# Two-layer transformer encoder with attention, a dense FFN and a routed MoE

A Trainium2 kernel in Tile, and a series of changes to it. Each change is traced through the code, then its result is given.

The kernel runs `dense()` for the attention layers and the dense FFN, then `moe()`, which sends each of 256 tokens to two of eight experts. Weights stream through `nc.sync.dma_start` into raw F32 buffers, and `issue_split` has ScalarE and VectorE turn them into high and low F32R parts, which `mm3` multiplies in three TensorE matmuls accumulated in PSUM. The expert work is a Python list `plan` of 17 segments; for each one `tc.If` on a token count picks a "two", "one", 64 or 32 mode, and `combine` adds the results into `h`. In the last segment `finish` and `store` handle four blocks of 256 columns and send them to `out`. Semaphores come from tracked tile accesses, and tiles of one tag share that tag's slots, each held until the last accessor of its tile is done.

## The inputs

The reference program's inputs, by name, type and shape:

~~~text
x: float32 [1, 256, 1024]
mem: float32 [1, 256, 1024]
g_attn: float32 [2, 1024]
w_in: float32 [2, 1024, 2560]
g_qk_na: float32 [2, 2, 64]
rpb_na: float32 [2, 6, 15, 31]
g_qk_dil: float32 [2, 2, 64]
g_mem: float32 [2, 1024]
w_mem_kv: float32 [2, 1024, 512]
g_qk_mem: float32 [2, 2, 64]
g_out: float32 [2, 1024]
w_out: float32 [2, 1024, 1024]
g_ffn: float32 [2, 1024]
w_gate_dense: float32 [1, 1024, 2816]
w_up_dense: float32 [1, 1024, 2816]
w_down_dense: float32 [1, 2816, 1024]
w_router: float32 [1, 1024, 8]
w_gate_moe: float32 [1, 8, 1024, 3584]
w_up_moe: float32 [1, 8, 1024, 3584]
w_down_moe: float32 [1, 8, 3584, 1024]
~~~

## The kernel

This version passes the check below. Parts that the changes do not touch are left out, as marked.

~~~python
import math
from contextlib import ExitStack
import concourse.bass as bass
import concourse.tile as tile
from concourse import mybir
from concourse._compat import with_exitstack
F32 = mybir.dt.float32
F32R = mybir.dt.float32r
BF16 = mybir.dt.bfloat16
I32 = mybir.dt.int32
AF = mybir.ActivationFunctionType
ALU = mybir.AluOpType
AX = mybir.AxisListType
D = 1024
T = 256
KT = D // 128
NT = T // 128
HD = 64
H_NA, H_DIL, H_MEM = 6, 6, 4
W_NA, W_DIL, W_MEM = H_NA * HD, H_DIL * HD, H_MEM * HD
GRID_W = 64
ROWS = T // GRID_W
NA_KH, NA_KW = 8, 16
RPB_H, RPB_W = 2 * NA_KH - 1, 2 * NA_KW - 1
DFF = 2816
NE = 8
DFE = 3584
EPS = 1e-6
CAP = 128
NEG = -1e30
C_ID, C_MADD, C_ROPE, C_LNC = 0, 128, 192, 448
C_IOTA = C_LNC + 2 * T
C_LT, C_NUM, C_ROWS, C_TRI, C_END = C_IOTA + 128, C_IOTA + 192, C_IOTA + 200, C_IOTA + 206, C_IOTA + 334
@with_exitstack
def encoder_kernel(ctx: ExitStack, tc: tile.TileContext, a: dict, consts: bass.AP, out: bass.AP):
    nc = tc.nc
    PSUM = bass.MemoryType.PSUM
    SPL, AHEAD = 3, 2
    const = ctx.enter_context(tc.tile_pool(name="const", bufs=1, reuse_waits="tile"))
    h = const.tile([128, NT, D], F32, name="h")
    cs = const.tile([128, 128], F32, name="cs")
    ones = const.tile([128, 1], F32, name="ones")
    gt = const.tile([128, 72], F32, name="gt")
    gq8 = const.tile([128, 8], F32, name="gq8")
# ... lines 45 to 47 left out
    G_ATTN, G_MEM, G_OUT, G_FFN, G_NA, G_QM = 0, 16, 32, 48, 64, 68
    groups = []
    raws = [const.tile([128, 2048], F32, name=f"raw{i}") for i in range(3)]
    his = [const.tile([128, 2048], F32R, name=f"whi{i}", tag=f"whi{i}") for i in range(SPL)]
    los = [const.tile([128, 2048], F32R, name=f"wlo{i}", tag=f"wlo{i}") for i in range(SPL)]
# ... lines 53 to 55 left out
    def wmat(ap, c0, n, kk=4):
        v = ap.rearrange("(k p) n -> p k n", p=128)
        return [v[:, i:i + kk, c0:c0 + n] for i in range(0, KT, kk)]
    def wrows(ap, k0, k1):
        v = ap.rearrange("(k p) n -> p k n", p=128)
        return [v[:, i:min(i + 2, k1), :] for i in range(k0, k1, 2)]
    def shaped(t, g):
        return t[:, :g.shape[1] * g.shape[2]].rearrange("p (a b) -> p a b", a=g.shape[1])
    def load(dst, src):
        with tc.issue_after(sent[0]) if sent and sent[0] else ExitStack():
            dma = nc.sync.dma_start(dst, src)
        if sent:
            sent[0] = dma.ins
    def halves(t):
        return [t[:, :1024], t[:, 1024:]]
# ... lines 71 to 84 left out
    def issue_split(engine=None):
        i = pos_["split"]
        t = raw.pop(i)
        g = groups[i]
        slot = (his[i % SPL], los[i % SPL]) if i < n_dense else slots[(i - n_dense) % len(slots)]
        hi, lo = (shaped(x, g) for x in slot)
        pieces = 2 if i < n_dense else 1
        w = g.shape[1] * g.shape[2] // pieces
        for c in range(pieces):
            x, xh, xl = (v[:, c * w:(c + 1) * w] for v in (t, *slot))
            nc.scalar.activation(xh, x, AF.Copy)
            (engine or nc.vector).tensor_tensor(xl, x, xh.bitcast(F32), op=ALU.subtract)
        spl[i] = (hi, lo)
        pos_["split"] += 1
        if any(t is x for x in once) and pos_["dma"] + len(free) >= n_dense + ONCE:
            pass
        elif i < pos_["end"]:
            (whole if i < n_dense else free).append(t)
            fill()
        else:
            raw[i] = t
    def next_group(ahead=None):
        i = pos_["use"]
        if ahead is None:
            ahead = AHEAD if i < n_dense else len(slots) - 1
        while pos_["split"] < min(len(groups), i + 1 + ahead, pos_["most"]):
            issue_split()
        pos_["use"] += 1
        return spl.pop(i)
    def more_raw(tag):
        if tag == "u":
            t = const.tile([128, 4096], F32, name="rawu", tag="u")
            whole.extend([t[:, :2048], t[:, 2048:]])
        else:
            whole.extend(const.tile([128, 2048], F32, name=f"raw{tag}{i}", tag=f"{tag}{i}") for i in range(2))
        fill()
    def released(i):
        free.append(raw.pop(i))
        fill()
    O_DIL, O_MEM = 3 * W_NA, 3 * W_NA + 3 * W_DIL
# ... lines 125 to 160 left out
    NCH = DFE // 512
    groups += expert_groups(0, list(range(NCH)))
    def mm3(ps, xs, ws, start, stop):
        (xh, xl), (wh, wl) = xs, ws
        nc.tensor.matmul(ps, xh, wh, start=start, stop=False)
        nc.tensor.matmul(ps, xh, wl, start=False, stop=False)
        return nc.tensor.matmul(ps, xl, wh, start=False, stop=stop).ins
    def rsqrt(pool, dst, src, scale, n):
        shape = [128] + (n if isinstance(n, list) else [n])
        xv, y, t = (pool.tile(shape, F32, name=f"rs_{v}{math.prod(shape)}", tag=f"rs_{v}", bufs=2) for v in "xyt")
        E = nc.vector
# ... lines 172 to 177 left out
    def row_rstd(pool, dst, src):
        ss = pool.tile([128, NT, 2], F32, name="ss", bufs=2)
        for part in range(4):
            last = square(pool.tile([128, D // 2], F32, name="junk"), ss, src, part)
        rstd_of(pool, dst, ss)
        return last
    def square(junk, ss, src, part):
        q, t = divmod(part, NT)
        return nc.scalar.activation(junk, src[:, t, q * 512:q * 512 + 512], AF.Square, accum_out=ss[:, t, q:q + 1]).ins
    def rstd_of(pool, dst, ss):
        nc.vector.tensor_tensor(ss[:, :, 0], ss[:, :, 0], ss[:, :, 1], op=ALU.add)
        rsqrt(pool, dst, ss[:, :, 0], 1.0 / D, NT)
    def gcol(base, l, k):
        return gt[:, base + 8 * l + k:base + 8 * l + k + 1]
    def dense():
        st = ExitStack()
        with st:
            dp = st.enter_context(tc.tile_pool(name="dense", bufs=1))
            psum = st.enter_context(tc.tile_pool(name="densep", bufs=1, space=PSUM))
            cd = dp.tile([128, C_IOTA - C_MADD], F32, name="cd")
            mh1 = const.tile([128, KT, T], F32R, name="mh1", tag="m0")
            ml1 = const.tile([128, KT, T], F32R, name="ml1", tag="m1")
            vm = [dp.tile([128, NT, W_MEM], F32, name=f"vm{l}") for l in range(2)]
            kmT = [dp.tile([128, 2, T], F32, name=f"kmT{l}") for l in range(2)]
            rs_m = dp.tile([128, NT], F32, name="rs_m")
# ... lines 203 to 207 left out
            warm = dp.tile([128, 1], F32, name="warm")
            nc.scalar.activation(warm, ones, AF.Exp)
            def bank(tag, bufs):
                return psum.tile([128, 512], F32, name=tag, tag=tag, bufs=bufs)
            def acc():
                return bank("acc", 3)
            def sbank():
                return bank("s", 2)
            def tr():
                return bank("tr", 2)
# ... lines 218 to 241 left out
            def head_norm(pool, src, n, between=None):
                v = src.rearrange("p t (h d) -> p t h d", d=HD)
                sq = pool.tile([128, NT, 6, HD], F32, name="hn_sq", tag="hn", bufs=2)[:, :, :n]
                ss = pool.tile([128, NT, 6], F32, name="hn_ss", bufs=2)[:, :, :n]
                rs = pool.tile([128, NT, 6], F32, name="hn_rs", bufs=2)[:, :, :n]
# ... lines 247 to 252 left out
            def to_heads(dst, src, c0, scale):
                pt = tr()
                for t in range(NT):
                    nc.tensor.transpose(pt[:, t * 128:(t + 1) * 128], src[:, t, c0:c0 + 128], ident)
                if scale is None:
                    nc.scalar.activation(dst, pt[:, :T], AF.Copy)
                else:
                    nc.scalar.activation(dst, pt[:, :T], AF.Copy, scale=scale)
            def halves_of_heads(pool, src, c0, scale, n):
# ... lines 262 to 264 left out
                if n is None:
                    hi, lo = (pool.tile([128, T], F32R, name=f"q{i}", bufs=2) for i in "hl")
                else:
                    both = pool.tile([128, 2, T], F32R, name="kk", tag=n)
# ... lines 269 to 277 left out
            def mem_keys(pool, l, xh, xl):
                km = pool.tile([128, NT, W_MEM], F32, name="km", tag="q_mem")
                def done(t, ps):
                    nc.scalar.activation(km[:, t, :], ps[:, :W_MEM], AF.Copy, scale=rs_m[:, t:t + 1])
                project(xh, xl, W_MEM, done)
                head_norm(pool, km, H_MEM)
                return km
            def mem_turn(l, km):
                for j in range(2):
                    to_heads(kmT[l][:, j, :], km, j * 128, gt[:, G_QM + 2 * l + 1:G_QM + 2 * l + 2])
            def mem_values(l, xh, xl):
                def done(t, ps):
                    nc.scalar.activation(vm[l][:, t, :], ps[:, :W_MEM], AF.Copy, scale=rs_m[:, t:t + 1])
                return project(xh, xl, W_MEM, done)
            def attention_layer(l):
                with ExitStack() as sa:
                    ap = sa.enter_context(tc.tile_pool(name=f"attn{l}", bufs=1, reuse_waits="tile"))
                    wk = ap
                    u = const.tile([128, KT, 2, T], F32R, name="u", tag="u")
                    uh, ul = u[:, :, 0, :], u[:, :, 1, :]
                    qk_dil = ap.tile([128, NT, 2 * W_DIL], F32, name="qk_dil")
                    qk_na = ap.tile([128, NT, 2 * W_NA], F32, name="qk_na")
                    v_dil = ap.tile([128, NT, W_DIL], F32, name="v_dil")
                    v_na = ap.tile([128, NT, W_NA], F32, name="v_na")
                    qmT = ap.tile([128, 2, T], F32, name="qmT")
                    rope = ap.tile([128, 2, NT, 2, HD], F32, name="rope")
                    gdil = ap.tile([128, 2, HD], F32, name="gdil")
                    rs_u = ap.tile([128, NT], F32, name="rs_u")
                    if l == 0:
                        mt = ap.tile([128, NT, D], F32, name="mt", tag="bias")
                        mh = ap.tile([128, KT, T], F32R, name="mh", tag="oh")
                        ml = ap.tile([128, KT, T], F32R, name="ml", tag="ol")
                        grow = ap.tile([72, 128], F32, name="grow", tag="sq", bufs=3)
# ... lines 311 to 332 left out
                    win = [ap.tile([128, H_NA // 2, span], F32, name=f"win{i}", tag=f"win{i}") for i in range(2)]
# ... lines 334 to 350 left out
                    bias = ap.tile([128, H_NA, 2 + ROWS, GRID_W], F32, name="bias", tag="bias")
# ... lines 352 to 361 left out
                    oh = ap.tile([128, KT, T], F32R, name="oh", tag="oh")
                    ol = ap.tile([128, KT, T], F32R, name="ol", tag="ol")
                    rs_o = ap.tile([128, 3, NT], F32, name="rs_o")
                    sqs = {}
                    def pair(j, q, k, scales=(None, None)):
                        return [halves_of_heads(wk, src, c0 + j * 128, sc, n)
                                for src, c0, sc, n in ((*q, scales[0], None), (*k, scales[1], f"win{j % 2}"))]
                    def attend(grp, pr, qT, kT, v, biases):
                        po, pTs = bank("o", 1), []
                        for j in range(2):
# ... lines 372 to 380 left out
                            mn = wk.tile([128, NT], F32, name="mn", bufs=4)
                            ls = wk.tile([128, NT], F32, name="ls", bufs=4)
                            p = wk.tile([128, NT, T], F32, name="p", bufs=3)
# ... lines 384 to 406 left out
                            pT = wk.tile([128, NT, T], F32, name="pT", bufs=2)
# ... lines 408 to 415 left out
                        sq = wk.tile([128, T], F32, name="sq", tag="sq", bufs=3)
# ... lines 417 to 424 left out
                    def group_rstd(grp, width):
                        pss = bank("o", 1)
                        for t in range(NT):
                            nc.tensor.matmul(pss[:, t:t + 1], sqs[grp][:, t * 128:(t + 1) * 128], ones,
                                             start=True, stop=True)
                        rsqrt(wk, rs_o[:, grp, :], pss[:, :NT], 1.0 / width, NT)
# ... lines 431 to 446 left out
                    def cols(dst, c0, n):
                        def done(t, ps):
                            nc.scalar.activation(dst[:, t, c0:c0 + n], ps[:, :n], AF.Copy, scale=rs_u[:, t:t + 1])
                        project(uh, ul, n, done)
                    def na_bias(hd):
                        return [bias[:, hd, 2 - 2 * t:2 - 2 * t + ROWS].rearrange("p a b -> p (a b)")
                                for t in range(NT)]
                    def dil_bias(hd):
                        return [lnc[:, t, :] for t in range(NT)]
                    for s in range(2):
                        cols(qk_dil, s * W_DIL, W_DIL)
                        x = qk_dil.rearrange("p t (s h d) -> p t s h d", s=2, d=HD)[:, :, s]
                        def turned():
                            t1 = wk.tile([128, NT, H_DIL, HD], F32, name="rp1", tag="hn", bufs=2)
                            rb = [rope[:, s, :, i, None, :].to_broadcast([128, NT, H_DIL, HD]) for i in range(2)]
                            nc.gpsimd.tensor_tensor(t1, x, rb[1], op=ALU.mult)
                            nc.vector.tensor_tensor(x, x, rb[0], op=ALU.mult)
                            hf = HD // 2
                            nc.vector.tensor_tensor(x[..., :hf], x[..., :hf], t1[..., hf:], op=ALU.add)
                            nc.vector.tensor_tensor(x[..., hf:], x[..., hf:], t1[..., :hf], op=ALU.add)
# ... lines 467 to 478 left out
                    q_mem = ap.tile([128, NT, W_MEM], F32, name="q_mem", tag="q_mem")
# ... lines 480 to 503 left out
            def dense_ffn():
                with ExitStack() as sf:
                    fp = sf.enter_context(tc.tile_pool(name="ffn", bufs=1, reuse_waits="tile"))
                    NF = DFF // 128
                    u = const.tile([128, KT, 2, T], F32R, name="u", tag="u")
                    uh, ul = u[:, :, 0, :], u[:, :, 1, :]
                    rs = fp.tile([128, NT], F32, name="rs")
# ... lines 511 to 513 left out
                    hTh = fp.tile([128, NF, T], F32R, name="hTh", tag="hTh")
                    hTl = fp.tile([128, NF, T], F32R, name="hTl", tag="hTl")
                    rsb = fp.tile([128, T], F32, name="rsb")
                    def turned_project(name):
                        wh, wl = next_group()
                        b = fp.tile([128, 2, T], F32, name="b", bufs=2)
                        d = fp.tile([128, 2, T], F32, name=name, bufs=2)
# ... lines 521 to 529 left out
                    rows = fp.tile([128, NT, 128], F32, name="rows")
# ... lines 531 to 533 left out
                    def gated(sg):
                        nc.vector.tensor_tensor(sg, sg, rb, op=ALU.mult)
                        nc.scalar.activation(sg, sg, AF.Silu)
                        nc.gpsimd.tensor_tensor(sg, sg, rb, op=ALU.mult)
# ... lines 538 to 572 left out
    def moe():
        with ExitStack() as st:
            mp = st.enter_context(tc.tile_pool(name="moe", bufs=1, reuse_waits="tile"))
            psum = st.enter_context(tc.tile_pool(name="moep", bufs=1, space=PSUM, reuse_waits="tile"))
            for i in range(RAW_MOE):
                whole.append(mp.tile([128, 2048], F32, name=f"rawm{i}"))
# ... lines 579 to 583 left out
            slots.append(halves(const.tile([128, 2048], F32R, name="wlast", tag=f"whi{b}")))
            def tr():
                return psum.tile([128, 512], F32, name="tr", bufs=2)
            def cb():
                return psum.tile([128, 512], F32, name="cb", bufs=2)
            ss = mp.tile([128, NT, 2], F32, name="ss")
            rs = mp.tile([128, NT], F32, name="rs")
            cm = mp.tile([128, C_TRI - C_IOTA], F32, name="cm")
            load(cm, consts[:, C_IOTA:C_TRI])
            tri = mp.tile([128, 128], F32, name="tri", tag="th", bufs=2)
            load(tri, consts[:, C_TRI:])
            hg = mp.tile([128, NT, D], F32, name="hg")
            gf = a["g_ffn"][1]
            load(hg[:, 1, :], bass.AP(tensor=gf.tensor, offset=gf.offset, ap=[[0, 128], [1, D]]))
            wr = mp.tile([128, KT, 32], F32, name="wr", tag="sg", bufs=2)
            padded = nc.gpsimd.memset(wr, 0.0)
            load(wr[:, :, :NE], a["w_router"][0].rearrange("(k p) e -> p k e", p=128))
            acc = mp.tile([128, 2048], F32, name="once")
            more = [mp.tile([128, 1024], F32, name="rawh"), *halves(acc)]
            once.extend(more[1:])
            phTs = [mp.tile([128, T], F32R, name=f"phT{i}") for i in range(3)]
            more += [mp.tile([128, 1024], F32, name="before", tag=v) for v in LATER]
# ... lines 606 to 612 left out
            whole.append(const.tile([128, 2048], F32, name="rawlast", tag=f"wlo{b}"))
            fill()
            junk = mp.tile([128, 512], F32, name="junk", tag="th", bufs=2)
# ... lines 616 to 621 left out
            hTs = [mp.tile([128, 4, T], F32, name=f"hT{i}", tag=f"x2{i}") for i in range(2)]
            more = psum.tile([128, 2, 512], F32, name="y", bufs=1)
# ... lines 624 to 635 left out
            pl = psum.tile([128, 512], F32, name="gu", bufs=2)
# ... lines 637 to 639 left out
            lgT = mp.tile([128, T], F32, name="lgT", tag="ph")
            def busy(ins, n, v=hTs[0][:, 0, :]):
                idle = psum.tile([128, 2, 512], F32, name="y", bufs=1)
                with tc.issue_after(ins):
                    for _ in range(n):
                        nc.tensor.matmul(idle[:, 0, :T], v[:, :128], v, start=True, stop=True)
# ... lines 646 to 649 left out
            lg = mp.tile([128, NT, NE], F32, name="lg")
# ... lines 651 to 655 left out
            first = mp.tile([128, NT, NE], F32, name="first")
            rank0 = mp.tile([128, NT], F32, name="rank0")
            selb0 = mp.tile([128, NT], BF16, name="selb0")
# ... lines 659 to 662 left out
            trib = mp.tile([128, 128], BF16, name="trib", tag="sg", bufs=2)
            oneb = mp.tile([128, 128], BF16, name="oneb", tag="tl", bufs=2)
            nc.vector.tensor_copy(trib, tri)
            nc.vector.memset(oneb, 1.0)
            def places(sel, n):
                pp = tr()
                nc.tensor.matmul(pp[:, 0:n], trib, sel[0], start=True, stop=True)
                nc.tensor.matmul(pp[:, n:2 * n], trib, sel[1], start=True, stop=False)
                nc.tensor.matmul(pp[:, n:2 * n], oneb, sel[0], start=False, stop=True)
                nc.tensor.matmul(pp[:, 2 * n:3 * n], oneb, sel[0], start=True, stop=False)
                return pp, nc.tensor.matmul(pp[:, 2 * n:3 * n], oneb, sel[1], start=False, stop=True)
            pp, placed = places([selb0[:, t:t + 1] for t in range(NT)], 1)
            busy(placed.ins, 1)
            pos0 = mp.tile([128, NT], F32, name="pos0")
            nc.vector.tensor_tensor(pos0, rank0, pp[:, :NT], op=ALU.add)
            regs = mp.tile([128, 2 * NE], I32, name="regs")
            nc.vector.tensor_copy(regs[:, 0:1], pp[:, NT:NT + 1])
            def places_of(i):
                return [mp.tile([128, KT, CAP], F32R, name=f"x{i}{j}", tag=f"x{i}{j}") for j in range(2)]
            xs = [places_of(0), None, places_of(2)]
            posS = mp.tile([128, NT, NE], F32, name="posS")
            gateS = mp.tile([128, NT, NE], F32, name="gateS")
            def one_hot(col, io, w=CAP):
                ph = mp.tile([128, NT, CAP], F32, name="ph", tag="ph")
                shape = [128, NT, CAP // w, w]
                nc.vector.tensor_tensor(ph.rearrange("p t (a b) -> p t a b", b=w),
                                        io[:, None, None, :w].to_broadcast(shape),
                                        (pos if col == 0 else posS)[:, :, col:col + 1, None].to_broadcast(shape),
                                        op=ALU.is_equal)
                return ph
            def turn_hot(ph, dst):
                pt = tr()
                for t in range(NT):
                    nc.tensor.transpose(pt[:, t * 128:(t + 1) * 128], ph[:, t, :], ident)
                nc.scalar.activation(dst, pt[:, :T], AF.Copy)
            def gather(col, first, slot, bank, between=None):
                io = cm[:, :128]
                if first:
                    io = mp.tile([128, 128], F32, name="io2", tag="eqm")
                    nc.vector.tensor_scalar(io, cm[:, :128], float(first), None, op0=ALU.add)
                at = pos0[:, :, None] if col == 0 else posS[:, :, col:col + 1]
                ph = mp.tile([128, NT, CAP], F32, name="ph", tag="ph")
# ... lines 705 to 708 left out
                for q in range(2):
                    px = bank().rearrange("p (k c) -> p k c", k=4)
                    for k in range(4):
                        kk = q * 4 + k
                        for t in range(NT):
                            nc.tensor.matmul(px[:, k, :], hg[:, t, kk * 128:(kk + 1) * 128], ph[:, t, :],
                                             start=t == 0, stop=t == NT - 1)
                    if between and q == 0:
                        got = between(last.ins)
                    d = xh[:, q * 4:q * 4 + 4, :]
# ... lines 719 to 723 left out
            m1 = mp.tile([128, NT], F32, name="m1")
            gtm = mp.tile([128, NT, NE, NE], F32, name="gtm")
            eqm = mp.tile([128, NT, NE, NE], F32, name="eqm")
            rank = mp.tile([128, NT, NE], F32, name="rank")
            sel = mp.tile([128, NT, NE], F32, name="sel")
            selb = mp.tile([128, NT, NE], BF16, name="selb")
# ... lines 730 to 732 left out
            def choices(ins):
                with tc.issue_after(ins):
                    nc.vector.tensor_tensor(gtm, lj, li, op=ALU.is_gt)
                    nc.vector.tensor_tensor(eqm, lj, li, op=ALU.is_equal)
                    nc.vector.tensor_tensor(eqm, eqm, lt[:, None].to_broadcast([128, NT, NE, NE]), op=ALU.mult)
                    nc.vector.tensor_tensor(gtm, gtm, eqm, op=ALU.add)
                    nc.vector.reduce_sum(rank, gtm, axis=AX.X)
                    nc.vector.tensor_scalar(selb, rank, 1.5, None, op0=ALU.is_lt)
                    nc.vector.tensor_scalar(sel, rank, 1.5, None, op0=ALU.is_lt)
                    nc.vector.reduce_max(m1, lg, axis=AX.X)
                return places([selb[:, t, :] for t in range(NT)], NE)[0]
            pp = gather(0, 0, 0, cb, choices)
            pos = mp.tile([128, NT, NE], F32, name="pos")
            nc.vector.scalar_tensor_tensor(pos.rearrange("p t e -> p (t e)"), sel.rearrange("p t e -> p (t e)"),
                                           -1024.0, pp[:, :2 * NE], op0=ALU.mult, op1=ALU.add)
            cnt = mp.tile([128, NE], F32, name="cnt")
            nc.vector.tensor_copy(cnt, pp[:, 2 * NE:3 * NE])
            gate = mp.tile([128, NT, NE], F32, name="gate")
            gs = mp.tile([128, NT], F32, name="gs")
            nc.vector.tensor_tensor(gate, lg, m1[:, :, None].to_broadcast([128, NT, NE]), op=ALU.subtract)
            for t in range(NT):
                last = nc.scalar.activation(gate[:, t, :], gate[:, t, :], AF.Exp, scale=rs[:, t:t + 1])
            with tc.issue_after(last.ins):
                nc.scalar.activation(m1[:, 0:1], ones, AF.Silu)
            nc.vector.tensor_tensor(gate, gate, sel, op=ALU.mult)
            nc.vector.reduce_sum(gs, gate, axis=AX.X)
            nc.vector.reciprocal(gs, gs)
            nc.vector.tensor_tensor(gate, gate, gs[:, :, None].to_broadcast([128, NT, NE]), op=ALU.mult)
            parts = []
            def spare(slot):
                return [v.rearrange("p k c -> p (k c)").rearrange("p (q n) -> p q n", q=2) for v in xs[slot]]
            def take(y, to=parts):
                yh, yl = to
                for q in range(2):
                    nc.scalar.activation(yh[:, q, :], y[q], AF.Copy)
                for q in range(2):
                    nc.vector.tensor_tensor(yl[:, q, :], y[q], yh[:, q, :].bitcast(F32), op=ALU.subtract)
            def combine(col, slot, bank, of=parts):
                yh, yl = of
                for q in range(2):
                    for t in range(NT):
                        pc = bank()
                        ts = slice(t * 128, t * 128 + 128)
                        pq = phTs[slot][:, ts]
                        nc.tensor.matmul(pc, pq, yh[:, q, :], start=True, stop=False)
                        nc.tensor.matmul(pc, pq, yl[:, q, :], start=False, stop=True)
                        hv = h[:, t, q * 512:q * 512 + 512]
                        nc.vector.scalar_tensor_tensor(hv, pc, gateS[:, t, col:col + 1], hv, op0=ALU.mult, op1=ALU.add)
            ov = out.rearrange("b (t p) d -> p (b t) d", p=128)
            ends = []
            def finish(c, y, ins):
                v = mp.tile([128, 256], F32, name="zc", tag=f"x{c // 2 * 2}{c % 2}")
                nc.scalar.activation(v, y, AF.Copy)
                ends.append((c, v))
                with tc.issue_after(ins):
                    if c:
                        store(*ends.pop(0))
                    if c == 3:
                        store(*ends.pop(0))
            def store(c, v):
                col, slot = plan[-1][0][:2]
                for t in range(NT):
                    pv = (tr if c % 2 else cb)()[:, :256]
                    nc.tensor.matmul(pv, phTs[slot][:, t * 128:t * 128 + 128].bitcast(F32), v, start=True, stop=True)
                    hv = h[:, t, c * 256:c * 256 + 256]
                    nc.vector.scalar_tensor_tensor(hv, pv, gateS[:, t, col:col + 1], hv, op0=ALU.mult, op1=ALU.add)
                    nc.sync.dma_start(ov[:, t, c * 256:c * 256 + 256], hv)
            yacc = [once[i].rearrange("p (q n) -> p q n", q=2) for i in range(2)]
            def segment(seg, mode, before, after):
                pos_["end"] = pos_["use"] + 12 * len(seg[2])
                if isinstance(mode, int):
                    small_segment(seg, mode, before, after)
                else:
                    for i in range(pos_["use"], pos_["split"]):
                        if i in raw:
                            released(i)
                    split_segment(seg, mode, before, after)
                while pos_["split"] < min(len(groups), pos_["end"] + len(slots) - 1):
                    issue_split()
                assert pos_["use"] == pos_["end"]
            def small_segment(seg, w, before, after):
                col, slot, chunks, _ = seg
                ng = 128 // w
                n = 1024 // ng
                xr = mp.tile([128, KT, 64], F32, name="xr", tag="tl", bufs=2)[:, :, :w]
                for q in range(2):
                    ks = slice(q * 4, q * 4 + 4)
                    nc.gpsimd.tensor_tensor(xr[:, ks, :], xs[slot][0][:, ks, :w].bitcast(F32),
                                            xs[slot][1][:, ks, :w].bitcast(F32), op=ALU.add)
                last_of_all = seg is plan[-1][0]
                rows = [cm[:, 198 + ng + j:199 + ng + j] for j in range(ng)]
                y = psum.tile([128, 2, 512], F32, name="y", bufs=1)[:, 0, :n]
                for i in range(pos_["use"], pos_["split"]):
                    spl.pop(i)
                def take_raw(many):
                    i = pos_["use"]
                    pos_["use"] += many
                    return list(range(i, i + many)), [shaped(raw[j], groups[j]) for j in range(i, i + many)]
                def gate_up(warm):
                    ps = psum.tile([128, 512], F32, name="gu", bufs=2)[:, :n]
                    for ks in ([0, 1], [2, 3], [4, 5], [6, 7]) if paired[col] else ([0, 1, 2, 3, 4, 5, 6, 7],):
                        taken, v = take_raw(len(ks))
                        half = len(ks) // 2
                        for k in ks:
                            for j in range(ng):
                                m, c0 = j * n // 512, j * n % 512
                                done = nc.tensor.matmul(ps[j * w:j * w + w, :], xr[:, k, :],
                                                 v[m * half + (k - ks[0]) // 2][:, k % 2, c0:c0 + n],
                                                 start=k == 0, stop=k == KT - 1)
                            if k % 2 and len(ks) == KT:
                                released(taken.pop(0))
                        for i in taken:
                            released(i)
                        if warm and ks[-1] < KT - 1:
                            busy(done.ins, 2, hg[:, 0, :T])
                    t = mp.tile([128, 512], F32, name="sg", bufs=2)[:, :n]
                    nc.scalar.copy(t, ps)
                    return t
                def turn(t):
                    nf = n // 128
                    pt = tr().rearrange("p (f c) -> p f c", f=4)[:, :nf, :]
                    for f in range(nf):
                        nc.tensor.transpose(pt[:, f, :], t[:, f * 128:(f + 1) * 128], ident)
                    s = mp.tile([128, 4, 64], F32, name="hs", tag="th", bufs=2)[:, :nf, :]
                    nc.scalar.activation(s, pt[:, :, :64], AF.Silu)
                    nc.vector.tensor_tensor(s, pt[:, :, 64:], s, op=ALU.mult)
                    return [s[:, f % nf, f // nf * w:f // nf * w + w] for f in range(4)]
                def down_columns(s):
                    for c in range(4):
                        taken, v = take_raw(1)
                        z = psum.tile([128, 512], F32, name="gu", bufs=2)[:, :256]
# ... lines 864 to 868 left out
                def take_parts():
                    hi, lo = ([v.rearrange("p q c -> p (q c)")[:, j * n:j * n + n] for j in range(ng)] for v in parts)
                    for j in range(ng):
                        nc.scalar.activation(hi[j], y, AF.Copy, scale=rows[j])
                    for j in range(ng):
                        nc.vector.scalar_tensor_tensor(lo[j], y, rows[j], hi[j].bitcast(F32), op0=ALU.mult,
                                                       op1=ALU.subtract)
                def down(s, first, last):
                    for f in range(4):
                        taken, v = take_raw(1)
                        for j in range(ng):
                            nc.tensor.matmul(y[j * w:j * w + w, :], s[f], v[0][:, 0, j * n:j * n + n],
                                             start=first and f == 0, stop=last and f == 3)
                        released(taken[0])
                s = None
# ... lines 884 to 907 left out
            def result():
                y = psum.tile([128, 2, 512], F32, name="y", bufs=1)
                return [y[:, q, :] for q in range(2)]
            def split_segment(seg, mode, before, after):
# ... lines 912 to 921 left out
                def turn(hc):
# ... lines 923 to 925 left out
                    th = mp.tile([128, 4, 128], F32R, name="th", bufs=2)
                    tl = mp.tile([128, 4, 128], F32R, name="tl", bufs=2)
# ... lines 928 to 930 left out
                def gate_up():
                    hcs = [mp.tile([128, 512], F32, name="sg", bufs=2) for _ in tiles]
                    ps = {}
                    def part(m, kg, i, w):
                        if i == 0 and kg == 0:
                            ps[m] = [psum.tile([128, 512], F32, name="gu", bufs=2) for _ in tiles]
# ... lines 937 to 961 left out
                def down(ths, first, last):
                    for f in range(4):
                        wh, wl = next_group()
                        for i, (th, tl) in enumerate(ths):
                            for q in range(2):
                                sl = slice(q * 512, q * 512 + 512)
                                mm3(y[i][q], (th[:, f, :], tl[:, f, :]), (wh[:, 0, sl], wl[:, 0, sl]),
                                    first and f == 0, last and f == 3)
                ths = None
                for c in chunks:
                    if last_of_all and c == chunks[-1]:
                        down(ths, c == chunks[1], True)
                        take(y[0])
                    hcs = gate_up()
                    for col_, slot_, v in before[chunks.index(c):][:1]:
                        if v:
                            take(v)
                        combine(col_, slot_, bank)
                    if c == 0 and col != 1:
                        turn_hot(one_hot(col, cm[:, :128]), phTs[slot])
                    if last_of_all and c == chunks[-1]:
                        combine(col, slot, bank)
                    elif ths is not None:
                        down(ths, c == chunks[1], False)
                    ths = hcs if mode == "two" and len(chunks) == 1 else [turn(hc) for hc in hcs]
                    if c == chunks[-1]:
                        for g in after:
                            gather(*g, bank)
                if last_of_all:
                    for c in range(4):
                        wh, wl = next_group()
                        zc = psum.tile([128, 512], F32, name="gu", bufs=2)[:, :256]
                        (th, tl), = ths
                        for f in range(4):
                            last = mm3(zc, (th[:, f, :], tl[:, f, :]), (wh[:, f, :], wl[:, f, :]), f == 0, f == 3)
                        finish(c, zc, last)
                    return
                down(ths, len(chunks) == 1, True)
                for i in reversed(range(len(tiles))):
                    v = y[i]
                    if col == 1:
                        for q in range(2):
                            if chunks[0] == 0:
                                nc.vector.tensor_copy(yacc[i][:, q, :], y[i][q])
                            else:
                                nc.vector.tensor_tensor(yacc[i][:, q, :], y[i][q], yacc[i][:, q, :], op=ALU.add)
                        v = [yacc[i][:, q, :] for q in range(2)]
                    if i and col != 1:
                        take(v, spare(slot))
                        combine(col, other, bank, spare(slot))
                    elif final and not i and col:
                        take(v)
                if final and col == 1 and mode == "one":
                    nc.vector.memset(yacc[1], 0.0)
            n0 = nc.values_load(regs[0:1, 0:1], min_val=0, max_val=T)
            paired = {c: c >= 4 for c in range(NE)}
            pos_["most"] = 1 << 30
            while pos_["split"] < pos_["use"] + len(slots) - 1:
                issue_split()
            nc.vector.memset(cnt[:, 0:1], 4.0 * T)
            num = cm[:, 192:200]
            rk = mp.tile([128, NE], F32, name="rk")
            perm = mp.tile([128, NE, NE], F32, name="perm", tag="sg", bufs=2)
            srt = mp.tile([128, NT, NE, NE], F32, name="srt", tag="gtm")
            tie = mp.tile([128, NE, NE], F32, name="tie", tag="eqm")
# ... lines 1027 to 1030 left out
            nc.vector.tensor_tensor(tie, tie, lt, op=ALU.mult)
            nc.vector.tensor_tensor(perm, perm, tie, op=ALU.add)
            nc.vector.reduce_sum(rk, perm, axis=AX.X)
            nc.vector.tensor_tensor(perm, num[:, :, None].to_broadcast([128, NE, NE]),
                                    rk[:, None, :].to_broadcast([128, NE, NE]), op=ALU.is_equal)
            for i, v in enumerate((num, cnt)):
                nc.vector.tensor_tensor(tie, perm, v[:, None, :].to_broadcast([128, NE, NE]), op=ALU.mult)
                nc.vector.reduce_sum(rk, tie, axis=AX.X)
                nc.vector.tensor_copy(regs[:, 1 + 7 * i:8 + 7 * i], rk[:, 1:])
            for dst, v in ((posS, pos), (gateS, gate)):
                nc.vector.tensor_tensor(srt, perm[:, None].to_broadcast([128, NT, NE, NE]),
                                        v[:, :, None, :].to_broadcast([128, NT, NE, NE]), op=ALU.mult)
                nc.vector.reduce_sum(dst, srt, axis=AX.X)
            every = list(range(NCH))
            ids = nc.values_load_multi_w_load_instructions(regs[0:1, 1:8], engines=[mybir.EngineType.SP],
                                                           min_val=0, max_val=NE - 1)[1]
            n_tok = nc.values_load_multi_w_load_instructions(regs[0:1, 8:15], min_val=0, max_val=T)[1]
            head, tail = every[:4], every[4:]
            plan = [((0, 0, every, True), [(2, 0, 2)]),
                    ((2, 2, every, True), [(7, 0, 1)]),
                    ((7, 1, head, True), [(1, 0, 0), (1, CAP, 2)]),
                    ((1, 0, [0], False), []),
                    ((7, 1, tail, True), [(6, 0, 1)]),
                    ((1, 0, [1], False), []),
                    ((6, 1, head, True), []),
                    ((1, 0, [2], False), []),
                    ((6, 1, tail, True), [(5, 0, 1)]),
                    ((1, 0, [3], False), []),
                    ((5, 1, head, True), []),
                    ((1, 0, [4], False), []),
                    ((5, 1, tail, True), [(3, 0, 1)]),
                    ((1, 0, [5], False), []),
                    ((3, 1, every, True), [(4, 0, 1)]),
                    ((1, 0, [6], True), []),
                    ((4, 1, every, True), [])]
            for seg, _ in plan[1:]:
                groups.extend(expert_groups(ids[seg[0] - 1], seg[2], paired[seg[0]], seg is plan[-1][0]))
            before = []
            def states():
                return [dict(raw), dict(spl), list(free), dict(pos_)]
            sent.clear()
            for seg, after in plan:
                saved, left = states(), []
                def arm(mode):
                    for d, v in zip((raw, spl, free, pos_), saved):
                        d.clear()
                        d.extend(v) if isinstance(d, list) else d.update(v)
                    segment(seg, mode, before if seg[3] else [], after)
                    left.append([[(k, id(v)) for k, v in sorted(raw.items())], sorted(spl), [id(v) for v in free],
                                 dict(pos_)])
                col = seg[0]
                n = n_tok[col - 1] if col else n0
                modes = [("two", CAP), ("one", 64), (64, 32), (32, 0)][0 if col < 4 else 1:2 if col < 3 else 4]
                def choose(modes):
                    if len(modes) == 1:
                        return arm(modes[0][0])
                    with tc.If(n > modes[0][1]) as br:
                        arm(modes[0][0])
                    with br.Else():
                        choose(modes[1:])
                if col == 0:
                    first_y = result()
                choose(modes)
                if col == 0:
                    xs[1] = places_of(1)
                    parts.extend(mp.tile([128, 2, 512], F32R, name=v, tag=v) for v in ("yh", "yl"))
                    take(first_y)
                assert all(x == left[0] for x in left), left
                if seg[3]:
                    before = [(*seg[:2], None)] + ([(1, 2, [yacc[1][:, q, :] for q in range(2)])] if col == 1 else [])
    RAW_MOE = 3
    ONCE = 72
    LATER = ["yh", "yl", "x10", "x11"]
    pos_["most"] = n_dense
    dense()
    moe()
_INS = ["x", "mem", "g_attn", "w_in", "g_qk_na", "rpb_na", "g_qk_dil", "g_mem", "w_mem_kv", "g_qk_mem",
        "g_out", "w_out", "g_ffn", "w_gate_dense", "w_up_dense", "w_down_dense", "w_router",
        "w_gate_moe", "w_up_moe", "w_down_moe"]
def _constants():
    import numpy as np
    c = np.zeros((128, C_END), np.float32)
    p = np.arange(128)
# ... lines 1114 to 1139 left out
def kernel(**inputs):
    import numpy as _np
    import concourse.bacc as _bacc
    import concourse.tile as _tile
    from concourse import mybir as _mybir
    from concourse.bass_utils import run_bass_kernel_spmd as _run
    nc = _bacc.Bacc("TRN2", target_bir_lowering=False, num_devices=1)
    arrays, args = {}, {}
    for name in _INS:
# ... lines 1149 to 1151 left out
        args[name] = nc.dram_tensor(f"in_{name}_dram", x.shape, _mybir.dt.from_np(x.dtype), kind="ExternalInput").ap()
    cat = [_np.asarray(inputs[nm]).reshape(16, 128) for nm in ("g_attn", "g_mem", "g_out", "g_ffn")]
    for nm in ("g_qk_na", "g_qk_mem"):
        cat.append(_np.tile(_np.asarray(inputs[nm]).reshape(4, HD), (1, 2)))
    arrays["gains_dram"] = _np.ascontiguousarray(_np.concatenate(cat))
    args["gains"] = nc.dram_tensor("gains_dram", (72, 128), F32, kind="ExternalInput").ap()
    arrays["consts_dram"] = _constants()
    consts = nc.dram_tensor("consts_dram", (128, C_END), F32, kind="ExternalInput").ap()
    out = nc.dram_tensor("out_dram", (1, T, D), F32, kind="ExternalOutput").ap()
    with _tile.TileContext(nc) as tc:
        encoder_kernel(tc, args, consts, out)
    r = _run(nc, [arrays], core_ids=[0])
    return r.results[0]["out_dram"]
~~~

## The check

Each version is built for the chip and then run in the instruction-level simulator with its race detector on. The run must end, and the outputs must be finite and agree with the reference within bounds. A version can fail by a data race (a PSUM bank conflict among them), a semaphore race, a deadlock, NaN or inf, wrong values, a read of memory that it has not written, or a refusal by the build. The simulator fills memory that was never written with NaN and refuses most reads of bytes that still belong to an earlier tile. Tile gives a tile its slot at its first write; tiles of one tag take their slots in the order in which the code first writes them, while other ready work may be reordered; a deadlock over slots is found when the kernel is built.

## Change 1, to the kernel above

~~~diff
--- before.py
+++ after.py
@@ -798,7 +798,7 @@
                     nc.vector.scalar_tensor_tensor(hv, pv, gateS[:, t, col:col + 1], hv, op0=ALU.mult, op1=ALU.add)
                     nc.sync.dma_start(ov[:, t, c * 256:c * 256 + 256], hv)
             yacc = [once[i].rearrange("p (q n) -> p q n", q=2) for i in range(2)]
-            def segment(seg, mode, before, after):
+            def segment(seg, mode, before, after, ahead=True):
                 pos_["end"] = pos_["use"] + 12 * len(seg[2])
                 if isinstance(mode, int):
                     small_segment(seg, mode, before, after)
@@ -807,7 +807,7 @@
                         if i in raw:
                             released(i)
                     split_segment(seg, mode, before, after)
-                while pos_["split"] < min(len(groups), pos_["end"] + len(slots) - 1):
+                while ahead and pos_["split"] < min(len(groups), pos_["end"] + len(slots) - 1):
                     issue_split()
                 assert pos_["use"] == pos_["end"]
             def small_segment(seg, w, before, after):
@@ -1037,6 +1037,7 @@
                 nc.vector.tensor_tensor(tie, perm, v[:, None, :].to_broadcast([128, NE, NE]), op=ALU.mult)
                 nc.vector.reduce_sum(rk, tie, axis=AX.X)
                 nc.vector.tensor_copy(regs[:, 1 + 7 * i:8 + 7 * i], rk[:, 1:])
+            nc.vector.scalar_tensor_tensor(regs[:, 15:16], rk[:, 2:3], 32.0 - CAP, rk[:, 3:4], op0=ALU.add, op1=ALU.max)
             for dst, v in ((posS, pos), (gateS, gate)):
                 nc.vector.tensor_tensor(srt, perm[:, None].to_broadcast([128, NT, NE, NE]),
                                         v[:, :, None, :].to_broadcast([128, NT, NE, NE]), op=ALU.mult)
@@ -1044,7 +1045,7 @@
             every = list(range(NCH))
             ids = nc.values_load_multi_w_load_instructions(regs[0:1, 1:8], engines=[mybir.EngineType.SP],
                                                            min_val=0, max_val=NE - 1)[1]
-            n_tok = nc.values_load_multi_w_load_instructions(regs[0:1, 8:15], min_val=0, max_val=T)[1]
+            *n_tok, few = nc.values_load_multi_w_load_instructions(regs[0:1, 8:16], min_val=0, max_val=T)[1]
             head, tail = every[:4], every[4:]
             plan = [((0, 0, every, True), [(2, 0, 2)]),
                     ((2, 2, every, True), [(7, 0, 1)]),
@@ -1068,13 +1069,14 @@
             before = []
             def states():
                 return [dict(raw), dict(spl), list(free), dict(pos_)]
-            sent.clear()
-            for seg, after in plan:
+            def restore(saved):
+                for d, v in zip((raw, spl, free, pos_), saved):
+                    d.clear()
+                    d.extend(v) if isinstance(d, list) else d.update(v)
+            def any_counts(seg, after):
                 saved, left = states(), []
                 def arm(mode):
-                    for d, v in zip((raw, spl, free, pos_), saved):
-                        d.clear()
-                        d.extend(v) if isinstance(d, list) else d.update(v)
+                    restore(saved)
                     segment(seg, mode, before if seg[3] else [], after)
                     left.append([[(k, id(v)) for k, v in sorted(raw.items())], sorted(spl), [id(v) for v in free],
                                  dict(pos_)])
@@ -1088,16 +1090,33 @@
                         arm(modes[0][0])
                     with br.Else():
                         choose(modes[1:])
-                if col == 0:
-                    first_y = result()
                 choose(modes)
-                if col == 0:
-                    xs[1] = places_of(1)
-                    parts.extend(mp.tile([128, 2, 512], F32R, name=v, tag=v) for v in ("yh", "yl"))
-                    take(first_y)
                 assert all(x == left[0] for x in left), left
+            def added_next(seg):
                 if seg[3]:
-                    before = [(*seg[:2], None)] + ([(1, 2, [yacc[1][:, q, :] for q in range(2)])] if col == 1 else [])
+                    before[:] = [(*seg[:2], None)]
+                    if seg[0] == 1:
+                        before.append((1, 2, [yacc[1][:, q, :] for q in range(2)]))
+            sent.clear()
+            first_y = result()
+            any_counts(*plan[0])
+            xs[1] = places_of(1)
+            parts.extend(mp.tile([128, 2, 512], F32R, name=v, tag=v) for v in ("yh", "yl"))
+            take(first_y)
+            added_next(plan[0][0])
+            then = states(), list(before)
+            with tc.If(few > 32) as br:
+                for seg, after in plan[1:]:
+                    any_counts(seg, after)
+                    added_next(seg)
+            with br.Else():
+                restore(then[0])
+                before[:] = then[1]
+                modes = ["two" if seg[0] == 1 else "one" if seg[0] == 2 else 32 for seg, _ in plan]
+                for i, (seg, after) in enumerate(plan[1:], 1):
+                    small_next = i + 1 < len(plan) and isinstance(modes[i + 1], int)
+                    segment(seg, modes[i], before if seg[3] else [], after, not small_next)
+                    added_next(seg)
     RAW_MOE = 3
     ONCE = 72
     LATER = ["yh", "yl", "x10", "x11"]
~~~

The change adds a register value `few` computed into `regs` and splits the plan after its first segment into a general arm and an arm of fixed small modes, with an `ahead` flag on `segment`. Two things are to be checked: whether `few` at most 32 bounds every count that the fixed modes assume, and whether `xs` still owns its slots in the `Else` arm after `finish` allocates `zc` in the other arm.

After the loop over `(num, cnt)`, `rk` holds the counts in falling order, and the new instruction writes the larger of `rk[2]` − 96 and `rk[3]` to column 15. With `few` at most 32, column 2 has at most 128 tokens, the `CAP` of "one". Column 3 and the smaller ones behind it have at most 32, and column 1 runs "two", 2 × 128 = `T`. The bound holds.

`places_of(0)` makes the tile of tag `x00` in pool `moe`, which has `bufs=1`. Column 1 works in slot 0, as `((1, 0, [0], False), [])` and the gather `(1, 0, 0)` say, and both arms walk `plan[1:]`. In the first arm the last segment's own `tc.If` contains `finish`, whose `zc` for `c` 0 asks for `x00`.

That single slot is held until every accessor of the `xs` tile is done, including those in the `Else` arm. The `Else` arm follows the first arm, the first arm needs the inner conditional, and the inner conditional waits for the slot. The circle closes when the kernel is built.

Verdict: it deadlocks.

Result: the version deadlocked.

~~~text
DeadlockException: Deadlock detected!
Tile zc_22727 (needed by I-21851, BassTileConditionalBlock from kernel.py::1089) is waiting for a slot of tag 'x00' of pool 'moe' (bufs=1); all of that tag's slots are held by x00_4870.
If the tiles on a line above must be live at the same time, raise bufs= for their tag or give some of them another tag.
  line 1180, in kernel: with _tile.TileContext(nc) as tc:
~~~

## Change 2, to the kernel above

This one passes the check and is taken as given; some later changes start from it.

~~~diff
--- before.py
+++ after.py
@@ -798,7 +798,7 @@
                     nc.vector.scalar_tensor_tensor(hv, pv, gateS[:, t, col:col + 1], hv, op0=ALU.mult, op1=ALU.add)
                     nc.sync.dma_start(ov[:, t, c * 256:c * 256 + 256], hv)
             yacc = [once[i].rearrange("p (q n) -> p q n", q=2) for i in range(2)]
-            def segment(seg, mode, before, after):
+            def segment(seg, mode, before, after, ahead=True):
                 pos_["end"] = pos_["use"] + 12 * len(seg[2])
                 if isinstance(mode, int):
                     small_segment(seg, mode, before, after)
~~~

## Change 3, to the kernel above

~~~diff
--- before.py
+++ after.py
@@ -781,7 +781,7 @@
             ov = out.rearrange("b (t p) d -> p (b t) d", p=128)
             ends = []
             def finish(c, y, ins):
-                v = mp.tile([128, 256], F32, name="zc", tag=f"x{c // 2 * 2}{c % 2}")
+                v = once[c // 2][:, c % 2 * 256:c % 2 * 256 + 256]
                 nc.scalar.activation(v, y, AF.Copy)
                 ends.append((c, v))
                 with tc.issue_after(ins):
~~~

The change makes `finish` place each column block in a 256-column slice of `once` instead of in a new `zc` tile under a tag of `xs`. Two things are to be checked: whether every earlier use of those bytes, as a raw weight buffer or through `yacc`, is over when `finish` writes them, and whether the four slices stay disjoint and intact until `store` has read them.

`once[0]` and `once[1]` are the two 1024-column halves of one F32 tile. `issue_split` drops a half at its `pass` branch, after which it is in neither `whole`, `free` nor `raw`. `yacc`, the same bytes, already has to keep column 1's sums from `(1, 0, [0], False)` to `(1, 0, [6], True)` while other segments load weights, so loads into it have ended by then. `yacc[0]` is taken at the end of that segment. `yacc[1]` is taken for `before` in the last one, and its `combine` must precede `store(0)`, which already sends columns of `h` to `out`. `store(0)` is issued in `finish(1, ...)`, and `finish(2, ...)` is the first call of `finish` to write `once[1]`. Tracked accesses to the tile order these reads before the writes.

For `c` 0 to 3 the slices are columns 0:256 and 256:512 of each half, disjoint and wholly written by the `AF.Copy`. `store` reads each one call later, the last two both at `c == 3`, and nothing rewrites them. Its matmul takes `v` as F32 beside `phTs` bitcast to F32, so the block arrives intact.

Verdict: it passes the check.

Result: the version passed the check.

## Change 4, on top of change 2

~~~diff
--- before.py
+++ after.py
@@ -781,7 +781,7 @@
             ov = out.rearrange("b (t p) d -> p (b t) d", p=128)
             ends = []
             def finish(c, y, ins):
-                v = mp.tile([128, 256], F32, name="zc", tag=f"x{c // 2 * 2}{c % 2}")
+                v = once[c // 2][:, c % 2 * 256:c % 2 * 256 + 256]
                 nc.scalar.activation(v, y, AF.Copy)
                 ends.append((c, v))
                 with tc.issue_after(ins):
@@ -807,7 +807,7 @@
                         if i in raw:
                             released(i)
                     split_segment(seg, mode, before, after)
-                while pos_["split"] < min(len(groups), pos_["end"] + len(slots) - 1):
+                while ahead and pos_["split"] < min(len(groups), pos_["end"] + len(slots) - 1):
                     issue_split()
                 assert pos_["use"] == pos_["end"]
             def small_segment(seg, w, before, after):
@@ -1044,7 +1044,7 @@
             every = list(range(NCH))
             ids = nc.values_load_multi_w_load_instructions(regs[0:1, 1:8], engines=[mybir.EngineType.SP],
                                                            min_val=0, max_val=NE - 1)[1]
-            n_tok = nc.values_load_multi_w_load_instructions(regs[0:1, 8:15], min_val=0, max_val=T)[1]
+            *n_tok, few = nc.values_load_multi_w_load_instructions(regs[0:1, 8:16], min_val=0, max_val=T)[1]
             head, tail = every[:4], every[4:]
             plan = [((0, 0, every, True), [(2, 0, 2)]),
                     ((2, 2, every, True), [(7, 0, 1)]),
@@ -1068,13 +1068,14 @@
             before = []
             def states():
                 return [dict(raw), dict(spl), list(free), dict(pos_)]
-            sent.clear()
-            for seg, after in plan:
+            def restore(saved):
+                for d, v in zip((raw, spl, free, pos_), saved):
+                    d.clear()
+                    d.extend(v) if isinstance(d, list) else d.update(v)
+            def any_counts(seg, after):
                 saved, left = states(), []
                 def arm(mode):
-                    for d, v in zip((raw, spl, free, pos_), saved):
-                        d.clear()
-                        d.extend(v) if isinstance(d, list) else d.update(v)
+                    restore(saved)
                     segment(seg, mode, before if seg[3] else [], after)
                     left.append([[(k, id(v)) for k, v in sorted(raw.items())], sorted(spl), [id(v) for v in free],
                                  dict(pos_)])
@@ -1088,16 +1089,33 @@
                         arm(modes[0][0])
                     with br.Else():
                         choose(modes[1:])
-                if col == 0:
-                    first_y = result()
                 choose(modes)
-                if col == 0:
-                    xs[1] = places_of(1)
-                    parts.extend(mp.tile([128, 2, 512], F32R, name=v, tag=v) for v in ("yh", "yl"))
-                    take(first_y)
                 assert all(x == left[0] for x in left), left
+            def added_next(seg):
                 if seg[3]:
-                    before = [(*seg[:2], None)] + ([(1, 2, [yacc[1][:, q, :] for q in range(2)])] if col == 1 else [])
+                    before[:] = [(*seg[:2], None)]
+                    if seg[0] == 1:
+                        before.append((1, 2, [yacc[1][:, q, :] for q in range(2)]))
+            sent.clear()
+            first_y = result()
+            any_counts(*plan[0])
+            xs[1] = places_of(1)
+            parts.extend(mp.tile([128, 2, 512], F32R, name=v, tag=v) for v in ("yh", "yl"))
+            take(first_y)
+            added_next(plan[0][0])
+            then = states(), list(before)
+            with tc.If(few > 32) as br:
+                for seg, after in plan[1:]:
+                    any_counts(seg, after)
+                    added_next(seg)
+            with br.Else():
+                restore(then[0])
+                before[:] = then[1]
+                modes = ["two" if seg[0] == 1 else "one" if seg[0] == 2 else 32 for seg, _ in plan]
+                for i, (seg, after) in enumerate(plan[1:], 1):
+                    small_next = i + 1 < len(plan) and isinstance(modes[i + 1], int)
+                    segment(seg, modes[i], before if seg[3] else [], after, not small_next)
+                    added_next(seg)
     RAW_MOE = 3
     ONCE = 72
     LATER = ["yh", "yl", "x10", "x11"]
~~~

The change moves the blocks of `finish` into `once`, makes `segment` obey `ahead`, loads an eighth register value `few`, and uses it to choose between general and fixed small modes after the first segment. Two things are to be checked: whether column 15 of `regs` is written before `few` is loaded from it, and whether `once` has no pending reader when `finish` writes it in either arm.

`regs` is an I32 tile of `2 * NE` = 16 columns. `nc.vector.tensor_copy(regs[:, 0:1], ...)` writes column 0, and `regs[:, 1 + 7 * i:8 + 7 * i]` writes columns 1 to 7 for `i` 0 and 8 to 14 for `i` 1. That is 1 + 7 + 7 = 15 columns. The changed load takes `regs[0:1, 8:16]`, columns 8 to 15, and `few` is the last of the eight. Column 15 has no writer, so the load reads bytes of the slot that this tile never filled and that still belong to whatever lay there earlier. The load precedes every segment and is unconditional, so either arm comes too late to matter. On a chip, too, the value steering `tc.If(few > 32)` would not be a count.

The second place is sound. `finish` now writes four disjoint 256-column slices of a tile allocated before the conditional, so it asks for no new slot, and only one arm runs. `yacc[0]` is taken when column 1 ends, and `yacc[1]` goes through `before` ahead of the first `store`. The refusal comes at the load of `regs`.

Verdict: it reads memory that it has not written, or goes out of bounds.

Result: the version read memory that it had not written, or went out of bounds.

~~~text
RuntimeError: Attempt to read data for sbuf tensor regs_4868 (id: 460) accessed memory that's potentially conflicting with
  - pT_4602 (line 407, id: 421)
~~~

## Change 5, on top of change 2

~~~diff
--- before.py
+++ after.py
@@ -1044,7 +1044,7 @@
             every = list(range(NCH))
             ids = nc.values_load_multi_w_load_instructions(regs[0:1, 1:8], engines=[mybir.EngineType.SP],
                                                            min_val=0, max_val=NE - 1)[1]
-            n_tok = nc.values_load_multi_w_load_instructions(regs[0:1, 8:15], min_val=0, max_val=T)[1]
+            *n_tok, few = nc.values_load_multi_w_load_instructions(regs[0:1, 8:16], min_val=0, max_val=T)[1]
             head, tail = every[:4], every[4:]
             plan = [((0, 0, every, True), [(2, 0, 2)]),
                     ((2, 2, every, True), [(7, 0, 1)]),
@@ -1068,13 +1068,14 @@
             before = []
             def states():
                 return [dict(raw), dict(spl), list(free), dict(pos_)]
-            sent.clear()
-            for seg, after in plan:
+            def restore(saved):
+                for d, v in zip((raw, spl, free, pos_), saved):
+                    d.clear()
+                    d.extend(v) if isinstance(d, list) else d.update(v)
+            def any_counts(seg, after):
                 saved, left = states(), []
                 def arm(mode):
-                    for d, v in zip((raw, spl, free, pos_), saved):
-                        d.clear()
-                        d.extend(v) if isinstance(d, list) else d.update(v)
+                    restore(saved)
                     segment(seg, mode, before if seg[3] else [], after)
                     left.append([[(k, id(v)) for k, v in sorted(raw.items())], sorted(spl), [id(v) for v in free],
                                  dict(pos_)])
@@ -1088,16 +1089,33 @@
                         arm(modes[0][0])
                     with br.Else():
                         choose(modes[1:])
-                if col == 0:
-                    first_y = result()
                 choose(modes)
-                if col == 0:
-                    xs[1] = places_of(1)
-                    parts.extend(mp.tile([128, 2, 512], F32R, name=v, tag=v) for v in ("yh", "yl"))
-                    take(first_y)
                 assert all(x == left[0] for x in left), left
+            def added_next(seg):
                 if seg[3]:
-                    before = [(*seg[:2], None)] + ([(1, 2, [yacc[1][:, q, :] for q in range(2)])] if col == 1 else [])
+                    before[:] = [(*seg[:2], None)]
+                    if seg[0] == 1:
+                        before.append((1, 2, [yacc[1][:, q, :] for q in range(2)]))
+            sent.clear()
+            first_y = result()
+            any_counts(*plan[0])
+            xs[1] = places_of(1)
+            parts.extend(mp.tile([128, 2, 512], F32R, name=v, tag=v) for v in ("yh", "yl"))
+            take(first_y)
+            added_next(plan[0][0])
+            then = states(), list(before)
+            with tc.If(few > 32) as br:
+                for seg, after in plan[1:]:
+                    any_counts(seg, after)
+                    added_next(seg)
+            with br.Else():
+                restore(then[0])
+                before[:] = then[1]
+                modes = ["two" if seg[0] == 1 else "one" if seg[0] == 2 else 32 for seg, _ in plan]
+                for i, (seg, after) in enumerate(plan[1:], 1):
+                    small_next = i + 1 < len(plan) and isinstance(modes[i + 1], int)
+                    segment(seg, modes[i], before if seg[3] else [], after, not small_next)
+                    added_next(seg)
     RAW_MOE = 3
     ONCE = 72
     LATER = ["yh", "yl", "x10", "x11"]
~~~

The change loads an eighth register value, `few`, from `regs` and uses it to choose, after the first segment, between the general plan and an arm of fixed small modes. Two things are to be checked: whether the `Else` arm can still read `xs` after the `zc` tiles of `finish` in the other arm share its tags, and whether column 15 of `regs` is written before it is loaded.

`places_of(0)` makes one tile under tag `x00` in pool `moe`, where `bufs=1`, and `finish` still creates `zc` under `x{c // 2 * 2}{c % 2}`, which is `x00` for `c` 0. Both arms of `tc.If(few > 32)` go through `plan[1:]`, where column 1 has slot 0 and `(1, 0, 0)` gathers into it. The first arm ends with `(4, 1, every, True)`, whose inner `tc.If` contains `finish`.

That inner conditional needs a slot of `x00`: two tiles want one slot. The holder, the `xs` tile, is released after all its accessors, and some are in the `Else` arm. The `Else` arm follows the first arm, which is incomplete without the inner conditional. Only one arm ever executes, but slots are assigned for both when the kernel is built, so the wait closes on itself there.

Column 15 is a second fault: the writes to `regs` cover columns 0, 1 to 7 and 8 to 14, while the load takes 8 to 15. That read happens only in a running kernel, so the slot deadlock is met first.

Verdict: it deadlocks.

Result: the version deadlocked.

~~~text
DeadlockException: Deadlock detected!
Tile zc_22726 (needed by I-21850, BassTileConditionalBlock from kernel.py::1088) is waiting for a slot of tag 'x00' of pool 'moe' (bufs=1); all of that tag's slots are held by x00_4870.
If the tiles on a line above must be live at the same time, raise bufs= for their tag or give some of them another tag.
  line 1179, in kernel: with _tile.TileContext(nc) as tc:
~~~
